# A change to a kernel

A Trainium2 kernel in raw Bass. Each change is traced through the code before it is run; then its result is given, and at the end why.

## The inputs

From the reference program:

~~~python
D_MODEL = 1024
BATCH = 1
SEQ = 256
DEPTH = 2
CHUNK = 64
N_A_LAYERS = DEPTH // 2
N_B_LAYERS = DEPTH - N_A_LAYERS
SSM_EXPAND = 2
D_INNER = SSM_EXPAND * D_MODEL
SSM_HEAD_DIM = 64
SSM_HEADS = D_INNER // SSM_HEAD_DIM
SSM_GROUPS = 8
SSM_HEADS_PER_GROUP = SSM_HEADS // SSM_GROUPS
D_STATE = 128
D_CONV = 4
CONV_DIM = D_INNER + 2 * SSM_GROUPS * D_STATE
D_IN_PROJ = 2 * D_INNER + 2 * SSM_GROUPS * D_STATE + SSM_HEADS
DT_MIN = 1e-3
DT_MAX = 1e-1
SB_HEADS = 16
SB_HEAD_DIM = D_MODEL // SB_HEADS
SB_WIDTH = SB_HEADS * SB_HEAD_DIM
Q_BLOCK = 128
D_FF = 4 * D_MODEL
DEEPNORM_ALPHA = (2 * DEPTH) ** 0.25
DEEPNORM_BETA = (8 * DEPTH) ** -0.25
LN_EPS = 1e-5
RMS_EPS = 1e-5
DEPTH_2 = 1
H_A = 8
HD_A = 64
W_A = H_A * HD_A
MOBA_BLOCK = 256
MOBA_TOPK = 3
Q_CHUNK = 64
NUM_BUCKETS = 32
MAX_EXACT = NUM_BUCKETS // 2
MAX_DISTANCE = 128
H_B = 4
HD_B = 128
W_B = H_B * HD_B
CONV_K = 4
DN_CHUNK = 64
N_GROUPS = 4
EXPERTS_PER_GROUP = 8
TOPK_IN_GROUP = 2
D_FF_EXPERT = 256
def setup_inputs(seed=0):
    out = dict(first_inputs(seed))
    for name, value in second_inputs(seed + 1).items():
        if name != "x":
            out[name + "_2"] = value
    return out
def setup_inputs(seed=0):
    import zlib
    import numpy as np
    out = dict(_drawn_inputs(seed))
    spreads = {}
    factors = {'ssm_conv_b': 3.473,
     'rel_bias_2': 3.225,
     'final_norm_w_2': 7.716,
     'norm1_w_2': 8.0,
     'norm2_w_2': 5.204,
     'b_mod_2': 3.135,
     'onorm_w_2': 8.0,
     'b_rg_2': 8.0,
     'b_re_2': 45.626}
    for name, (base, spread) in spreads.items():
        noise = np.random.default_rng([zlib.crc32(name.encode()), seed]).standard_normal(out[name].shape)
        drawn = base * np.exp(spread * noise) if base else spread * noise
        out[name] = jnp.asarray(drawn.astype(out[name].dtype))
    for name, factor in factors.items():
        out[name] = (out[name] * factor).astype(out[name].dtype)
    return out
~~~

## The kernel

This version passes the check below. Parts that the changes do not touch are left out, as marked.

~~~python
from contextlib import ExitStack
import concourse.bass as bass
from concourse import mybir
F32 = mybir.dt.float32
F32R = mybir.dt.float32r
ACT = mybir.ActivationFunctionType
ALU = mybir.AluOpType
AX_X = mybir.AxisListType.X
P = 128
T = 256
TT = T // P
D = 1024
KD = D // P
ALPHA = 4.0 ** 0.25
LN_EPS = 1e-5
RMS_EPS = 1e-5
EPS2 = 1e-6
NEG = -1e30
D_INNER = 2048
XT_TILES = D_INNER // P
GROUPS = 8
PAIRS = 16
CHUNKS = 16
SB_PAIRS = 8
EXPERTS = 32
H_A = 8
H_B = 4
UNIT = 2048
RING = 4
COUNTS = [("in", 24), ("out", 8), ("mod0", 4), ("mlp0", 32), ("mod1", 4), ("k", 4), ("q", 4), ("v", 4), ("o", 4),
          ("mod2", 4), ("mlp1", 32), ("mod3", 4), ("qa", 2), ("ka", 2), ("va", 2), ("conv2", 6), ("zb", 2), ("gate", 8),
          ("mod4", 4), ("up_a", 2), ("up_b", 2), ("wout2", 4), ("mod5", 4), ("moe", 96)]
FIRST = {}
_n = 0
for _name, _count in COUNTS:
    FIRST[_name] = _n
    _n += _count
UNITS = _n
CONST = {}
_n = 0
for _name, _count in [("ident", 128), ("anti", 128), ("triu_ones", 256), ("mask_neg", 256), ("later", 128),
                      ("before", 128), ("rank", 8)]:
    CONST[_name] = (_n, _n + _count)
    _n += _count
CONST_W = _n
COLS = {}
_n = 0
for _name, _count in [("conv_w", 128), ("conv_b", 32), ("skip", 16), ("norm_w", 16), ("conv2_w", 48), ("c", 8)]:
    COLS[_name] = (_n, _n + _count)
    _n += _count
COLS_W = _n
ROWS = {}
_n = 0
for _name, _count in [("dt_bias", 32), ("a_log", 32), ("a_log2", 4), ("dt_bias2", 4), ("onorm", 128),
                      ("b_route", 36)]:
    ROWS[_name] = (_n, _n + _count)
    _n += _count
ROWS_W = _n
SMALL_W = 76
TABLE_W = 384
CROWD = P
def unit(first, p, i=0, per=0):
    u = first + p
    return u // RING + i * (per // RING), u % RING
def wait(eng, sem, value):
    if isinstance(value, int) and value <= 0:
        return
    eng.wait_ge(sem, value)
class Steps:
    def __init__(self, eng, sem):
        self.eng, self.sem, self.n = eng, sem, 0
    def __call__(self, instruction):
        self.n += 1
        instruction.then_inc(self.sem, 1)
        self.eng.wait_ge(self.sem, self.n)
def build(nc, x, weights, small, consts, levels, onehot, cols, rows, ln_rows, rms_rows, b_mod, rel_bias, out):
    with ExitStack() as ctx:
        def at(name, kib, shape, dt=F32):
            return nc.alloc_sbuf_tensor_at(name, shape, dt, offset=16512 + int(kib * 1024))
        def sem(name):
            return ctx.enter_context(nc.semaphore(name))
        ctx.enter_context(nc.sbuf_tensor("arena", [P, 212800 // 4], F32))
        PS = ctx.enter_context(nc.psum_tensor("banks", [P, 8, 512], F32))
        table_dram = nc.dram_tensor("bias_table", (H_A, TABLE_W), F32)
        raw = [at(f"raw{j}", 8 * j, [P, UNIT]) for j in range(RING)]
        hi = [at(f"w_hi{j}", 32 + 8 * j, [P, UNIT], F32R) for j in range(RING)]
        lo = [at(f"w_lo{j}", 64 + 8 * j, [P, UNIT], F32R) for j in range(RING)]
        h = at("h", 96, [P, TT, D])
        hTh = at("hT_hi", 104, [P, KD, T], F32R)
        hTl = at("hT_lo", 112, [P, KD, T], F32R)
        const = at("const", 120, [P, CONST_W])
        col = at("col", 124.25, [P, COLS_W])
        row = at("row", 125.25, [P, ROWS_W])
        tiny = at("tiny", 126.25, [P, 384])
        ln_row = at("ln_gain_bias", 128, [P, 2, D])
        ident = const[:, slice(*CONST["ident"])]
        anti = const[:, slice(*CONST["anti"])]
        triu_ones = const[:, slice(*CONST["triu_ones"])]
        triu, ones = triu_ones[:, 0:128], triu_ones[:, 128:256]
        mask_neg = const[:, slice(*CONST["mask_neg"])]
        later = const[:, slice(*CONST["later"])]
        before = const[:, slice(*CONST["before"])]
        rank = const[:, slice(*CONST["rank"])]
        cc = {n: col[:, a:b] for n, (a, b) in COLS.items()}
        rr = {n: row[:, a:b] for n, (a, b) in ROWS.items()}
        stats = tiny[:, 0:24].rearrange("p (t c s) -> p t c s", t=2, c=2)
        mv = tiny[:, 24:28].rearrange("p (t s) -> p t s", t=2)
        veps, rstd, nmean = tiny[:, 28:30], tiny[:, 30:32], tiny[:, 32:34]
        mhalf = tiny[:, 34:42]
        ms8, rs8 = tiny[:, 42:50], tiny[:, 50:58]
        ncs = tiny[:, 64:128]
        sx, st, su, sv = tiny[:, 128:192], tiny[:, 192:256], tiny[:, 256:320], tiny[:, 320:384]
        sw = at("softplus_ln", 202.75, [P, 64])[:, :]
        dt_all = at("dt", 202.25, [P, 64])[:, :]
        da_all = at("da", 202.5, [P, 64])[:, :]
        small_raw = at("w_small", 188, [P, KD * SMALL_W])
        small_hi = at("w_small_hi", 203, [P, KD * SMALL_W], F32R)
        small_lo = at("w_small_lo", 205.375, [P, KD * SMALL_W], F32R)
        wsh = small_hi[:, :].rearrange("p (k n) -> p k n", k=KD)
        wsl = small_lo[:, :].rearrange("p (k n) -> p k n", k=KD)
        xbcT = at("xbcT", 136, [P, 32, T])
        zT = at("zT", 168, [P, XT_TILES, T])
        X = at("X", 184, [P, TT, D_INNER])
        yTh = at("yT_hi", 152, [P, 2, GROUPS, T], F32R)
        yTl = at("yT_lo", 136, [P, XT_TILES, T], F32R)
        acc = [at(f"conv{b}", 184 + 2 * b, [P, 2, T]) for b in range(2)]
        dec = [at(f"decay{b}", 104 + 3 * b, [P, 2, 384]) for b in range(3)]
        cbs = [at(f"cb{b}", 113 + 1.5 * b, [P, 384]) for b in range(2)]
        ysq = [at(f"y_sq{b}", 116 + 2 * b, [P, 2, T]) for b in range(2)]
        ysk = [at(f"y_skip{b}", 200 + b, [P, T]) for b in range(2)]
        rbuf = [at(f"relu{b}", 160 + 2 * b, [P, 512]) for b in range(2)]
        sbuf = [at(f"relu_sq{b}", 164 + 2 * b, [P, 512]) for b in range(2)]
        aTh = [at(f"act_hi{b}", 168 + 2 * b, [P, 2, T], F32R) for b in range(2)]
        aTl = [at(f"act_lo{b}", 172 + 2 * b, [P, 2, T], F32R) for b in range(2)]
        pre = at("pre_norm", 176, [P, TT, D])
        kT = at("kT", 160, [P, 8, T])
        qT = at("qT", 168, [P, 8, T])
        V = at("v", 176, [P, TT, D])
        oTh = at("oT_hi", 184, [P, 8, T], F32R)
        oTl = at("oT_lo", 192, [P, 8, T], F32R)
        abuf = [at("soft0", 200, [P, 2, 384]), at("soft1", 104, [P, 2, 384])]
        nbuf = [at(f"neg_log{b}", 107 + 3 * b, [P, 2, 384]) for b in range(2)]
        wbuf = [at(f"weight{b}", 113 + 3 * b, [P, 2, 384]) for b in range(2)]
        mod = at("mod", 136, [P, 6, D])
        c_hi = at("c_hi", 126.1875, [P, KD], F32R)
        c_lo = at("c_lo", 126.21875, [P, KD], F32R)
        rms_row = [at("rms_gain0", 184, [P, D]), at("rms_gain1", 116, [P, D])]
        hn = at("normed", 128, [P, TT, D])
        qaT = at("qaT", 160, [P, 4, T])
        kaT = at("kaT", 164, [P, 4, T])
        va = at("va", 168, [P, TT, 512])
        zb = at("z_b", 172, [P, TT, 512])
        qkvT = at("qkvT", 176, [P, 12, T])
        acc2 = [at(f"conv2_{b}", 188 + 2 * b, [P, 2, T]) for b in range(2)]
        gate_a = at("gate_a", 128, [P, TT, D])
        gate_b = at("gate_b", 188, [P, TT, D])
        yaTh = at("yaT_hi", 160, [P, 4, T], F32R)
        yaTl = at("yaT_lo", 164, [P, 4, T], F32R)
        hank = at("bias_rows", 104, [P, H_A, 384])
        prob = [at(f"prob{b}", 196 + 1.5 * b, [P, 384]) for b in range(2)]
        pTb = [at(f"probT{b}", 199 + 1.5 * b, [P, 384]) for b in range(2)]
        tabs = at("bias_table_sb", 196, [33, 2 * TABLE_W])
        relb = at("rel_bias_sb", 199, [33, H_A])
        tiny2 = at("tiny2", 127.75, [P, 64])
        mx, nmx, sums, l2r = (tiny2[:, 16 * n:16 * n + 16] for n in range(4))
        yrs = mx
        bg = tiny[:, 64:80].rearrange("p (t n) -> p t n", t=2)
        beta = tiny[:, 80:88]
        gdec = tiny[:, 88:96]
        ncum = tiny[:, 96:104]
        necum = tiny[:, 104:112]
        ecum = tiny[:, 112:120]
        rn = at("l2_rstd", 104, [P, 8, T])
        XiT = at("inverse_T", 104, [P, 8, P])
        Xi = at("inverse", 108, [P, 8, P])
        NT = at("system_T", 112, [P, 8, P])
        Ub = at("half_product", 116, [P, 8, P])
        lev = at("level_masks", 136, [P, 8, P])
        LT = at("level_T", 140, [P, 8, P])
        PT = at("score_T", 168, [P, 8, P])
        kd = at("k_decayed", 196, [P, 4, P])
        R = at("right_side", 198, [P, 4, P])
        S1 = at("state", 200, [P, 4, P])
        v1 = at("v_tile1", 184, [P, 4, P])
        vn0 = at("v_new0", 186, [P, 4, P])
        ob = at("o_delta", 112, [P, TT, 512])
        osq = at("o_sq", 108, [P, TT, 512])
        ybTh = at("ybT_hi", 104, [P, 4, T], F32R)
        ybTl = at("ybT_lo", 116, [P, 4, T], F32R)
        mm_a = at("mix", 176, [P, TT, D])
        lg = at("logits", 176, [P, TT, 36])
        route = at("route_tmp", 176.5, [P, 5, TT, 8])
        rsc = tiny[:, 128:144]
        le = at("route_le", 177.75, [P, TT, 32])
        comb = at("combine", 178, [P, TT, 32])
        gather = at("gather", 160, [P, 4, TT, P])
        scatter = at("scatter", 164, [P, 4, T])
        scat = at("scatter_now", 180, [P, T])
        slots = at("slot_numbers", 181, [P, P])
        slot_comb = at("slot_weights", 182, [P, EXPERTS])
        place = at("places", 182.25, [P, 16])
        most = at("most", 182.5, [P, 1], mybir.dt.int32)
        hgh = at("group_T_hi", 168, [P, KD, P], F32R)
        hgl = at("group_T_lo", 172, [P, KD, P], F32R)
        yg = at("group_y", 184, [P, D])
        gbuf = [at(f"gate_silu{b}", 188 + 2 * b, [P, 512]) for b in range(2)]
        ubuf = [at(f"gated{b}", 192 + 2 * b, [P, 512]) for b in range(2)]
        eTh = [at(f"exp_hi{b}", 136 + 2 * b, [P, 2, T], F32R) for b in range(2)]
        eTl = [at(f"exp_lo{b}", 140 + 2 * b, [P, 2, T], F32R) for b in range(2)]
        final_row = at("final_gain", 196, [P, D])
        fin = at("result", 144, [P, TT, D])
        class Signals(dict):
            def __missing__(self, name):
                self[name] = sem(name)
                return self[name]
        S = Signals()
        raw_ready = [S[f"raw_ready{j}"] for j in range(RING)]
        def bank(n, m=1):
            return PS[:, n, :] if m == 1 else PS[:, n:n + m, :]
        def tr_bank(n, b):
            return PS[:, b, :].rearrange("p (c t) -> p c t", c=4)
        block = ctx.enter_context(nc.Block())
        @block.sync
        def _(sp):
            sp.dma_start(h[:, :, :], x.rearrange("(t p) d -> p t d", p=P)).then_inc(S["x_in"], 16)
            sp.dma_start(const[:, :], consts).then_inc(S["const_in"], 16)
            sp.dma_start(small_raw[:, :], small).then_inc(S["const_in"], 16)
            sp.dma_start(col[:, :], cols).then_inc(S["const_in"], 16)
            sp.dma_start(row[:, :], rows.to_broadcast([P, ROWS_W])).then_inc(S["const_in"], 16)
            for j in range(RING):
                sp.dma_start(raw[j][:, :], weights[j]).then_inc(raw_ready[j], 16)
            def load(q, j):
                sp.wait_ge(S["w_lo_done"], 4 * q + j - 3)
                sp.dma_start(raw[j][:, :], weights[bass.ds(4 * q + j, 1), :, :].rearrange("o p n -> (o p) n")
                             ).then_inc(raw_ready[j], 16)
            with sp.Fori(1, UNITS // RING) as q:
                for j in range(RING):
                    load(q, j)
            for j in range(UNITS % RING):
                load(UNITS // RING, j)
            for t in range(TT):
                sp.wait_ge(S["fin_ready"], t + 1)
                sp.dma_start(out[t * P:(t + 1) * P, :], fin[:, t, :]).then_inc(S["out_done"], 16)
            sp.wait_ge(S["out_done"], 16 * TT)
        @block.scalar
        def _(act):
            A = act.activation
            step = Steps(act, S["act_step"])
            def split(q, j):
                if isinstance(q, int) and 4 * q + j >= UNITS:
                    return
                act.wait_ge(raw_ready[j], 16 * q + 16)
                wait(act, S["unit_done"], 4 * q + j - 3)
                A(hi[j][:, :], raw[j][:, :], ACT.Copy).then_inc(S["w_hi_done"], 1)
            def to_T(r, banks=4):
                for n in range(4):
                    act.wait_ge(S["tr_done"], 4 * r + n + 1)
                    A(hTh[:, 4 * (n % 2):4 * (n % 2) + 4, n // 2 * P:(n // 2 + 1) * P],
                      tr_bank(n, banks + n), ACT.Copy).then_inc(S["tr_hi"], 1)
            def softplus(n, ready, before=0):
                act.wait_ge(S[ready[0]], ready[1])
                step(A(st[:, 0:n], sx[:, 0:n], ACT.Abs))
                A(st[:, 0:n], st[:, 0:n], ACT.Exp, scale=-1.0).then_inc(S[ready[2]], 1)
                act.wait_ge(S[ready[2]], before + 1)
                A(sw[:, 0:n], st[:, 0:n], ACT.Ln, bias=1.0).then_inc(S[ready[2]], 1)
# ... lines 266 to 297 left out
            def y_square(g):
                act.wait_ge(S["yg_done"], 2 * g + 2)
                wait(act, S["ms_done"], g - 1)
                A(ysq[g % 2][:, :, :], zT[:, 2 * g:2 * g + 2, :], ACT.Square).then_inc(S["sq_done"], 1)
            def y_high(g):
                for c in range(2):
                    act.wait_ge(S["yn_done"], 2 * g + c + 1)
                    A(yTh[:, c, g, :], zT[:, 2 * g + c, :], ACT.Copy).then_inc(S["yhi"], 1)
# ... lines 306 to 320 left out
            def plain_splits(first, count):
                for p in range(count):
                    q, j = unit(first, p)
                    split(q + 1, j)
            def layer_norm(r):
                for t in range(TT):
                    act.wait_ge(S["ln_norm_in"], TT * r + t + 1)
                    A(pre[:, t, :], pre[:, t, :], ACT.Identity, bias=nmean[:, t:t + 1], scale=rstd[:, t:t + 1]
                      ).then_inc(S["ln_norm"], 1)
            def mlp(m, first):
                def relu(j, q, s, i, n):
                    act.wait_ge(S["unit_done"], 4 * q + s + 1)
                    A(rbuf[n % 2][:, :], PS[:, n % 4, :], ACT.Relu).then_inc(S["relu_done"], 1)
                def high(j, n):
                    act.wait_ge(S["sq2_done"], j + 1)
                    A(aTh[n % 2][:, :, :], sbuf[n % 2][:, :].rearrange("p (c t) -> p c t", c=2), ACT.Copy
                      ).then_inc(S["act_hi"], 1)
# ... lines 338 to 378 left out
            def o_high(p):
                act.wait_ge(S["sb_o"], p + 1)
                A(oTh[:, p, :], PS[:, 6 + p % 2, 0:T], ACT.Copy).then_inc(S["oT_hi_done"], 1)
# ... lines 382 to 458 left out
            def probT(n):
                act.wait_ge(S["s_tr"], n + 1)
                wait(act, S["s_o"], n - 1)
                A(pTb[n % 2][:, :], PS[:, 2 + n % 2, 0:384], ACT.Copy).then_inc(S["s_pT"], 1)
            def ya_high(p):
                act.wait_ge(S["s_o"], 2 * p + 2)
                A(yaTh[:, p, :], PS[:, 4 + p % 2, 0:T], ACT.Copy).then_inc(S["ya_hi"], 1)
# ... lines 466 to 517 left out
                def high(e, n):
                    act.wait_ge(S["e_tr"], e + 1)
                    A(eTh[n % 2][:, :, 0:nt * P], PS[:, 2, 0:2 * nt * P].rearrange("p (c t) -> p c t", c=2), ACT.Copy
                      ).then_inc(S["act_hi"], 1)
                def silu(q, s, e, n):
                    act.wait_ge(S["unit_done"], 4 * q + s + 1)
                    for t in range(nt):
                        A(gbuf[n % 2][:, 256 * t:256 * t + 256], PS[:, n % 2 if nt == 1 else t, 0:256], ACT.Silu
                          ).then_inc(S["g_silu"], 1)
                def group_high(g):
                    for c in range(2):
                        act.wait_ge(S["tr_done"], 28 + 2 * g + c + 1)
                        A(hgh[:, 4 * c:4 * c + 4, :], tr_bank(0, 7), ACT.Copy).then_inc(S["tr_hi"], 1)
                def scatter_now(g):
                    wait(act, S["sc_mm"], 2 * g)
                    A(scat[:, :], scatter[:, bass.ds(g, 1), :].rearrange("p o t -> p (o t)"), ACT.Copy
                      ).then_inc(S["scat_done"], 1)
# ... lines 535 to 566 left out
            crowd = act.value_load(most[0:1, 0:1], min_val=0, max_val=T)
            with act.If(crowd <= CROWD):
                moe(1)
            with act.Else():
# ... lines 571 to 573 left out
        def _(pe):
            mm = pe.matmul
            def product(out, a, b, start, stop):
                mm(out, a[0], b[0], start=start, stop=False)
                mm(out, a[0], b[1], start=False, stop=False)
                return mm(out, a[1], b[0], start=False, stop=stop)
            def unit_T(q, j, xT, outs):
                pe.wait_ge(S["w_lo_done"], 4 * q + j + 1)
                w = [t[:, :].rearrange("p (k f) -> p k f", k=KD) for t in (hi[j], lo[j])]
                for c in range(2):
                    for k in range(KD):
                        last = product(outs[c], [t[:, k, c * P:(c + 1) * P] for t in w],
                                       [f(k) for f in xT], k == 0, k == KD - 1)
                last.then_inc(S["unit_done"], 1)
# ... lines 588 to 607 left out
            def tiles(*parts):
                return [lambda k, s=s: s[:, k, :] for s in parts]
# ... lines 610 to 612 left out
            def small_product(outs, c0, n):
                for t in range(TT):
                    for k in range(KD):
                        last = product(outs[t], [f(k)[:, t * P:(t + 1) * P] for f in hT],
                                       [s[:, k, c0:c0 + n] for s in (wsh, wsl)], k == 0, k == KD - 1)
                return last
            pe.wait_ge(S["small_lo_done"], 1)
            small_product([PS[:, 4, 0:32], PS[:, 4, 32:64]], 0, 32).then_inc(S["small_mm"], 1)
            def in_unit(q, j):
                unit_T(q, j, hT, [PS[:, j, c * T:(c + 1) * T] for c in range(2)])
# ... lines 623 to 646 left out
            def scores(g):
                wait(pe, S["cb_read"], g - 1)
                b, c = xbcT[:, 16 + g, :], xbcT[:, 24 + g, :]
                mm(PS[:, g % 2, 0:256], b[:, 0:P], c, start=True, stop=True)
                mm(PS[:, g % 2, 256:384], b[:, P:T], c[:, P:T], start=True, stop=True).then_inc(S["cb_mm"], 1)
            def running(hp):
                wait(pe, S["d_read"], hp - 1)
                for c in range(2):
                    o, n = PS[:, 2 + hp % 2, c * T:(c + 1) * T], 2 * hp + c
                    mm(o, da[:, 0, n:n + 1].to_broadcast([P, P]), triu_ones, start=True, stop=False)
                    last = mm(o[:, P:T], da[:, 1, n:n + 1].to_broadcast([P, P]), triu, start=False, stop=True)
                last.then_inc(S["csb_done"], 1)
            def head_y(hp):
                pe.wait_ge(S["m_ready"], hp + 1)
                wait(pe, S["y_read"], hp - 1)
                for c in range(2):
                    o, n, m = PS[64 * c:64 * c + 64, 4 + hp % 2, 0:T], 2 * hp + c, dec[hp % 3][:, c, :]
                    mm(o, X[:, 0, 64 * n:64 * n + 64], m[:, 0:T], start=True, stop=False)
                    last = mm(o[:, P:T], X[:, 1, 64 * n:64 * n + 64], m[:, T:T + P], start=False, stop=True)
                last.then_inc(S["y_done"], 1)
# ... lines 667 to 674 left out
            def group_scale(g):
                pe.wait_ge(S["y_rstd"], g + 1)
                for t in range(TT):
                    last = mm(PS[:, 6 + g % 2, T + t * P:T + (t + 1) * P],
                              yrs[:, 2 * g + t:2 * g + t + 1].to_broadcast([P, P]), ident, start=True, stop=True)
                last.then_inc(S["ms_wide"], 1)
# ... lines 681 to 692 left out
            def out_unit(n):
                pe.wait_ge(S["ylo"], 4 * (n % 4) + 4)
                q, j = unit(FIRST["out"], n)
                unit_N(q, j, [lambda k: yTh[:, k % 2, k // 2, :], lambda k: yTl[:, k, :]], 4 * (n % 4), 4,
                       [[PS[:, 2 * (n // 4) + t, :] for t in range(TT)]], n % 4 == 0, n % 4 == 3)
# ... lines 698 to 721 left out
                def up(q, s, n):
                    unit_T(q, s, hT, [PS[:, n % 4, c * T:(c + 1) * T] for c in range(2)])
                def down(q, s, n, start=False, stop=False):
                    unit_N(q, s, tiles(aTh[n % 2], aTl[n % 2]), 0, 2, outs, start, stop)
# ... lines 726 to 754 left out
            def sb_scores(p):
                wait(pe, S["sb_zl"], p - 1)
                for c in range(2):
                    k, r, o = kT[64 * c:64 * c + 64, p, :], qT[64 * c:64 * c + 64, p, :], PS[:, 2 * (p % 2) + c, :]
                    mm(o[:, 0:T], k[:, 0:P], r, start=True, stop=True)
                    last = mm(o[:, T:T + P], k[:, P:T], r[:, P:T], start=True, stop=True)
                last.then_inc(S["sb_z"], 1)
# ... lines 762 to 800 left out
            pe.wait_ge(S["tab_in"], 32)
            pe.wait_ge(S["pool_init"], 1 + 1)
            mm(PS[0:H_A, 7, 0:TABLE_W], relb[:, :], tabs[:, 0:TABLE_W], start=True, stop=True
               ).then_inc(S["small_mm"], 1)
# ... lines 805 to 829 left out
            def s_probT(n):
                pe.wait_ge(S["s_norm"], n + 1)
                wait(pe, S["s_pT"], n - 1)
                for c in range(3):
                    last = pe.transpose(tr_bank(0, 2 + n % 2)[:, c, :], prob[n % 2][:, c * P:(c + 1) * P], ident)
                last.then_inc(S["s_tr"], 1)
            def s_values(n):
                p = n // 2
                pe.wait_ge(S["s_pT"], n + 1)
                wait(pe, S["ya_lo"], p - 1)
                o, f = PS[64 * (n % 2):64 * (n % 2) + 64, 4 + p % 2, 0:T], slice(64 * n, 64 * n + 64)
                mm(o, va[:, 0, f], pTb[n % 2][:, 0:T], start=True, stop=False)
                mm(o[:, P:T], va[:, 1, f], pTb[n % 2][:, T:384], start=False, stop=True).then_inc(S["s_o"], 1)
# ... lines 843 to 882 left out
            def tile(n, t):
                return qkvT[:, n, t * P:(t + 1) * P]
# ... lines 885 to 910 left out
            def four(b, t, lhsT, rhs):
                for n in range(H_B):
                    last = mm(tr_bank(0, b)[:, n, :], lhsT(4 * t + n), rhs(4 * t + n), start=True, stop=True)
                return last
# ... lines 915 to 963 left out
                def gate_up(q, s, half, n):
                    unit_N(q, s, xT, 4 * half, 4, [[PS[:, n % 2 if nt == 1 else t, :] for t in range(nt)]],
                           half == 0, half == 1, nt)
# ... lines 967 to 975 left out
                def down(q, s, e, n, start, stop):
                    pe.wait_ge(S["act_lo"], 32 + e + 1)
                    unit_N(q, s, tiles(eTh[n % 2], eTl[n % 2]), 0, 2, outs, start, stop, nt)
# ... lines 979 to 1046 left out
            crowd = pe.value_load(most[0:1, 0:1], min_val=0, max_val=T)
            with pe.If(crowd <= CROWD):
                moe(1)
            with pe.Else():
                moe(2)
        @block.vector
        def _(dve):
            tt, ts, stt = dve.tensor_tensor, dve.tensor_scalar, dve.scalar_tensor_tensor
            step = Steps(dve, S["dve_step"])
            def split(q, j):
                if isinstance(q, int) and 4 * q + j >= UNITS:
                    return
                dve.wait_ge(S["w_hi_done"], 4 * q + j + 1)
                tt(lo[j][:, :], raw[j][:, :], hi[j][:, :].bitcast(F32), ALU.subtract).then_inc(S["w_lo_done"], 1)
            def to_T(r, banks=4):
                for n in range(4):
                    dve.wait_ge(S["tr_hi"], 4 * r + n + 1)
                    a = (slice(None), slice(4 * (n % 2), 4 * (n % 2) + 4), slice(n // 2 * P, (n // 2 + 1) * P))
                    tt(hTl[a], tr_bank(n, banks + n), hTh[a].bitcast(F32), ALU.subtract).then_inc(S["tr_lo"], 1)
# ... lines 1066 to 1127 left out
            def skip(hp):
                dve.wait_ge(S["y_done"], hp + 1)
                wait(dve, S["yg_done"], hp - 1)
                stt(ysk[hp % 2][:, :], xbcT[:, hp, :], cc["skip"][:, hp:hp + 1], PS[:, 4 + hp % 2, 0:T], ALU.mult,
                    ALU.add).then_inc(S["y_read"], 1)
            def mean_square(g):
                dve.wait_ge(S["ms_done"], g + 1)
                ts(yrs[:, 2 * g:2 * g + 2], PS[:, 6 + g % 2, 0:2], 1.0 / 256, RMS_EPS, ALU.mult, ALU.add
                   ).then_inc(S["ms_read"], 1)
            def y_norm(g):
                dve.wait_ge(S["ms_wide"], g + 1)
                for c in range(2):
                    ct = 2 * g + c
                    stt(zT[:, ct, :], zT[:, ct, :], cc["norm_w"][:, ct:ct + 1], PS[:, 6 + g % 2, T:2 * T], ALU.mult,
                        ALU.mult).then_inc(S["yn_done"], 1)
            def y_low(g):
                for c in range(2):
                    dve.wait_ge(S["yhi"], 2 * g + c + 1)
                    tt(yTl[:, 2 * g + c, :], zT[:, 2 * g + c, :], yTh[:, c, g, :].bitcast(F32), ALU.subtract
                       ).then_inc(S["ylo"], 1)
# ... lines 1148 to 1167 left out
            def plain_splits(first, count):
                for p in range(count):
                    q, j = unit(first, p)
                    split(q + 1, j)
# ... lines 1172 to 1189 left out
                def square(j, n):
                    dve.wait_ge(S["relu_done"], j + 1)
                    tt(sbuf[n % 2][:, :], rbuf[n % 2][:, :], rbuf[n % 2][:, :], ALU.mult).then_inc(S["sq2_done"], 1)
                def low(j, n):
                    dve.wait_ge(S["act_hi"], j + 1)
                    tt(aTl[n % 2][:, :, :], sbuf[n % 2][:, :].rearrange("p (c t) -> p c t", c=2),
                       aTh[n % 2][:, :, :].bitcast(F32), ALU.subtract).then_inc(S["act_lo"], 1)
# ... lines 1197 to 1214 left out
            def mod_read(k, bank):
                dve.wait_ge(S["mod_in"], 16)
                dve.wait_ge(S["unit_done"], FIRST[f"mod{k}"] + 4)
                for c in range(2):
                    a = mod[:, k, 512 * c:512 * c + 512]
                    tt(a, a, PS[:, bank + c, :], ALU.add).then_inc(S["mod_read"], 1)
                plain_splits(FIRST[f"mod{k}"], 4)
# ... lines 1222 to 1230 left out
            def o_low(p):
                dve.wait_ge(S["oT_hi_done"], p + 1)
                tt(oTl[:, p, :], PS[:, 6 + p % 2, 0:T], oTh[:, p, :].bitcast(F32), ALU.subtract
                   ).then_inc(S["oT_lo_done"], 1)
# ... lines 1235 to 1256 left out
            def norm_gain(r):
                dve.wait_ge(S["rms_rows_in"], 16 * r + 16)
                dve.wait_ge(S["mod_read"], 4 if r == 0 else 10)
                step(stt(mod[:, 3 * r + 1, :], mod[:, 3 * r + 1, :], 1.0, rms_row[r][:, :], ALU.add, ALU.mult))
# ... lines 1261 to 1307 left out
            def s_max(n):
                dve.wait_ge(S["s_mm"], n + 1)
                for c, (a, b) in enumerate(((0, P), (P, 384))):
                    last = dve.reduce_max(mx[:, 2 * n + c:2 * n + c + 1], PS[:, n % 2, a:b], axis=AX_X)
                step(last)
                ts(nmx[:, 2 * n:2 * n + 2], mx[:, 2 * n:2 * n + 2], -1.0, None, ALU.mult).then_inc(S["s_max"], 1)
            def ya_low(p):
                dve.wait_ge(S["ya_hi"], p + 1)
                tt(yaTl[:, p, :], PS[:, 4 + p % 2, 0:T], yaTh[:, p, :].bitcast(F32), ALU.subtract
                   ).then_inc(S["ya_lo"], 1)
# ... lines 1318 to 1329 left out
            ya_low(3)
            norm_gain(1)
            def per(v, n=P):
                return v.rearrange("p (n o) -> p n o", o=1).to_broadcast([P, v.shape[1], n])
            dve.wait_ge(S["small_mm"], 4 + 1)
            ts(l2r, PS[:, 0, 0:16], EPS2, None, ALU.add).then_inc(S["l2_ms"], 1)
            dve.wait_ge(S["small_mm"], 5 + 1)
            ts(ncum, PS[:, 1, 0:8], -1.0, None, ALU.mult).then_inc(S["small_read"], 1)
            dve.wait_ge(S["small_read"], 3 + 1)
            for t in range(TT):
                dve.wait_ge(S["gb_mm"], t + 1)
                for n in range(H_B):
                    m = 4 * t + n
                    last = stt(LT[:, m, :], tr_bank(0, 4 + t)[:, n, :], ncum[:, m:m + 1], mask_neg[:, 0:P], ALU.add,
                               ALU.add)
                last.then_inc(S["dec_arg"], 1)
            dve.wait_ge(S["small_act"], 1 + 1)
            step(ts(necum, ecum, -1.0, None, ALU.mult))
            dve.wait_ge(S["silu_done"], 16 + 4)
            for n in range(4):
                dve.wait_ge(S["l2_bc"], n + 1)
                a = qkvT[:, 2 * n:2 * n + 2, :]
                stt(a, a, 128.0 ** -0.5 if n < 2 else 1.0, PS[:, n, :].rearrange("p (c t) -> p c t", c=2), ALU.mult,
                    ALU.mult).then_inc(S["l2_done"], 1)
            dve.wait_ge(S["small_act"], 1)
            for t in range(TT):
                dve.wait_ge(S["kk_mm"], t + 1)
                dve.wait_ge(S["dec_exp"], t + 1)
                b = slice(4 * t, 4 * t + 4)
                tt(Ub[:, b, :], tr_bank(0, t), LT[:, b, :], ALU.mult).then_inc(S["kk_read"], 1)
            for t in range(TT):
                dve.wait_ge(S["qk_mm"], t + 1)
                b = slice(4 * t, 4 * t + 4)
                tt(PT[:, b, :], tr_bank(0, 2 + t), LT[:, b, :], ALU.mult).then_inc(S["pt_done"], 1)
            dve.wait_ge(S["vk_tr"], 2)
            tt(R[:, :, :], tr_bank(0, 6), per(beta[:, 0:4]), ALU.mult).then_inc(S["vk_read"], 1)
            dve.tensor_copy(v1[:, :, :], tr_bank(0, 7)).then_inc(S["vk_read"], 1)
            dve.wait_ge(S["vk_tr"], 3)
            tt(kd[:, :, :], tr_bank(0, 0), LT[:, 0:4, P - 1:P].to_broadcast([P, 4, P]), ALU.mult
               ).then_inc(S["vk_read"], 1)
            for t in range(TT):
                dve.wait_ge(S["m_tr"], t + 1)
                tt(Xi[:, 4 * t:4 * t + 4, :], tr_bank(0, 4 + t), per(beta[:, 4 * t:4 * t + 4]), ALU.mult
                   ).then_inc(S["m_read"], 1)
            dve.wait_ge(S["lev_in"], 16)
            def wide(m):
                return m.rearrange("p (o n) -> p o n", o=1).to_broadcast([P, 4, P])
            for t in range(TT):
                dve.wait_ge(S["n_read"], t + 1)
                b = slice(4 * t, 4 * t + 4)
                step(tt(XiT[:, b, :], NT[:, b, :], wide(lev[:, 0, :]), ALU.mult))
                step(tt(XiT[:, b, :], wide(ident), XiT[:, b, :], ALU.subtract))
                step(tt(Xi[:, b, :], Xi[:, b, :], wide(lev[:, 7, :]), ALU.mult))
                tt(Xi[:, b, :], wide(ident), Xi[:, b, :], ALU.subtract).then_inc(S["x_upd"], 1)
            for m in range(1, 7):
                for t in range(TT):
                    dve.wait_ge(S["vt_mm"], 2 * m + t - 1)
                    b = slice(4 * t, 4 * t + 4)
                    if m < 6:
                        tt(Xi[:, b, :], Xi[:, b, :], tr_bank(0, 2 + t), ALU.subtract)
                    tt(XiT[:, b, :], XiT[:, b, :], tr_bank(0, 4 + t), ALU.subtract).then_inc(S["x_upd"], 1)
            dve.wait_ge(S["ks_mm"], 1)
            for n in range(H_B):
                last = stt(R[:, n, :], tr_bank(0, 0)[:, n, :], necum[:, 4 + n:5 + n], v1[:, n, :], ALU.mult, ALU.add)
            step(last)
            tt(R[:, :, :], R[:, :, :], per(beta[:, 4:8]), ALU.mult).then_inc(S["r1_done"], 1)
            dve.wait_ge(S["ks_mm"], 2)
            dve.wait_ge(S["o_part"], 2)
            for n in range(H_B):
                o = ob[:, 1, n * P:(n + 1) * P]
                last = stt(o, tr_bank(0, 1)[:, n, :], ecum[:, 4 + n:5 + n], o, ALU.mult, ALU.add)
            step(last)
            o8 = ob[:, :, :].rearrange("p t (n d) -> p (t n) d", d=P)
            q8 = osq[:, :, :].rearrange("p t (n d) -> p (t n) d", d=P)
            step(tt(osq[:, :, :], ob[:, :, :], ob[:, :, :], ALU.mult))
            step(dve.reduce_sum(rs8, q8, axis=AX_X))
            ts(rs8, rs8, 1.0 / P, EPS2, ALU.mult, ALU.add).then_inc(S["o_stat"], 1)
            dve.wait_ge(S["o_rstd"], 1)
            step(tt(o8, o8, per(rs8), ALU.mult))
            step(tt(o8, o8, rr["onorm"].rearrange("p (o n) -> p o n", o=1).to_broadcast([P, 8, P]), ALU.mult))
            tt(ob[:, :, :], ob[:, :, :], zb[:, :, :], ALU.mult).then_inc(S["o_scaled"], 1)
            for t in range(TT):
                dve.wait_ge(S["yb_hi"], t + 1)
                a = ybTh[:, :, t * P:(t + 1) * P]
                tt(ybTl[:, :, t * P:(t + 1) * P], tr_bank(0, 5 + t), a.bitcast(F32), ALU.subtract
                   ).then_inc(S["yb_lo"], 1)
            plain_splits(FIRST["up_a"], 4)
            dve.wait_ge(S["unit_done"], FIRST["wout2"])
            for t in range(TT):
                for c in range(2):
                    s = slice(512 * c, 512 * c + 512)
                    tt(mm_a[:, t, s], PS[:, 2 * c + t, :], gate_a[:, t, s], ALU.mult)
                    last = tt(gate_b[:, t, s], PS[:, 4 + 2 * c + t, :], gate_b[:, t, s], ALU.mult)
                last.then_inc(S["up_part"], 1)
            to_T(5)
            plain_splits(FIRST["wout2"], 4)
            def residual(r, last_unit, banks, gate):
                dve.wait_ge(S["unit_done"], last_unit)
                for t in range(TT):
                    for c in range(2):
                        s = slice(512 * c, 512 * c + 512)
                        last = tt(pre[:, t, s], PS[:, banks + 2 * c + t, :], gate[:, s], ALU.mult)
                    last.then_inc(S["res_t"], 1)
            residual(0, FIRST["mod5"], 0, mod[:, 2, :])
            rms(1)
            to_T(6, 0)
            mod_read(5, 4)
            def over(v, n):
                return v.rearrange("p (t o) -> p t o", o=1).to_broadcast([P, TT, n])
            def first_best(dst, v, best, tmp, n):
                step(tt(dst, v, over(best, n), ALU.is_equal))
                step(tt(dst, dst, rank[:, 0:n].rearrange("p (o n) -> p o n", o=1).to_broadcast([P, TT, n]), ALU.mult))
                step(dve.reduce_max(tmp, dst, axis=AX_X))
                step(tt(dst, dst, over(tmp, n), ALU.is_equal))
            dve.wait_ge(S["small_mm"], 6 + 1)
            tt(lg[:, :, :], PS[:, 0, 0:128].rearrange("p (t n) -> p t n", t=TT)[:, :, 0:36],
               rr["b_route"].rearrange("p (o n) -> p o n", o=1).to_broadcast([P, TT, 36]), ALU.add
               ).then_inc(S["small_read"], 1)
            dve.wait_ge(S["small_read"], 4 + 1)
            step(dve.reduce_max(rsc[:, 0:2], lg[:, :, 0:4], axis=AX_X))
            ts(rsc[:, 2:4], rsc[:, 0:2], -1.0, None, ALU.mult).then_inc(S["rt_max"], 1)
            oh_g, leg, oh1, oh2 = route[:, 0, :, 0:4], route[:, 2, :, :], route[:, 3, :, :], route[:, 4, :, :]
            first_best(oh_g, lg[:, :, 0:4], rsc[:, 0:2], rsc[:, 6:8], 4)
            for t in range(TT):
                g4 = oh_g[:, t, :].rearrange("p (g o) -> p g o", o=1).to_broadcast([P, 4, 8])
                step(tt(le[:, t, :].rearrange("p (g e) -> p g e", g=4),
                        lg[:, t, 4:36].rearrange("p (g e) -> p g e", g=4), g4, ALU.mult))
                step(dve.reduce_sum(leg[:, t, :], le[:, t, :].rearrange("p (g e) -> p e g", g=4), axis=AX_X))
            step(dve.reduce_max(rsc[:, 8:10], leg, axis=AX_X))
            first_best(oh1, leg, rsc[:, 8:10], rsc[:, 6:8], 8)
            step(stt(leg, oh1, NEG, leg, ALU.mult, ALU.add))
            step(dve.reduce_max(rsc[:, 10:12], leg, axis=AX_X))
            first_best(oh2, leg, rsc[:, 10:12], rsc[:, 6:8], 8)
            tt(rsc[:, 10:12], rsc[:, 10:12], rsc[:, 8:10], ALU.subtract).then_inc(S["rt_max"], 1)
            dve.wait_ge(S["small_act"], 2 + 3)
            step(ts(rsc[:, 12:14], rsc[:, 10:12], 1.0, None, ALU.add))
            step(tt(rsc[:, 12:14], rsc[:, 12:14], rsc[:, 4:6], ALU.mult))
            step(dve.reciprocal(rsc[:, 12:14], rsc[:, 12:14]))
            step(tt(rsc[:, 10:12], rsc[:, 10:12], rsc[:, 12:14], ALU.mult))
            step(tt(oh1, oh1, over(rsc[:, 12:14], 8), ALU.mult))
            step(tt(oh2, oh2, over(rsc[:, 10:12], 8), ALU.mult))
            step(tt(oh1, oh1, oh2, ALU.add))
            for t in range(TT):
                g4 = oh_g[:, t, :].rearrange("p (g o) -> p g o", o=1).to_broadcast([P, 4, 8])
                e4 = oh1[:, t, :].rearrange("p (o e) -> p o e", o=1).to_broadcast([P, 4, 8])
                last = tt(comb[:, t, :].rearrange("p (g e) -> p g e", g=4), g4, e4, ALU.mult)
            last.then_inc(S["rt_done"], 1)
            dve.wait_ge(S["small_mm"], 7 + 1)
            step(dve.tensor_copy(place[:, 0:12], PS[:, 2, 0:12]))
            step(dve.reduce_max(place[:, 12:13], place[:, 8:12], axis=AX_X))
            dve.tensor_copy(most[:, :], place[:, 12:13]).then_inc(S["small_read"], 1)
            dve.wait_ge(S["small_read"], 5 + 1)
            b = FIRST["moe"]
            def moe(nt):
                def low(e, n):
                    dve.wait_ge(S["act_hi"], 32 + e + 1)
                    tt(eTl[n % 2][:, :, 0:nt * P], PS[:, 2, 0:2 * nt * P].rearrange("p (c t) -> p c t", c=2),
                       eTh[n % 2][:, :, 0:nt * P].bitcast(F32), ALU.subtract).then_inc(S["act_lo"], 1)
                def gated(e, n):
                    for t in range(nt):
                        dve.wait_ge(S["g_silu"], nt * e + t + 1)
                        w = (slot_comb[:, bass.ds(e, 1)] if nt == 1
                             else comb[:, t, bass.ds(e, 1)])
                        s = slice(256 * t, 256 * t + 256)
                        stt(ubuf[n % 2][:, s], PS[:, n % 2 if nt == 1 else t, 256:512], w, gbuf[n % 2][:, s],
                            ALU.mult, ALU.mult).then_inc(S["gu_done"], 1)
                def group_low(g):
                    for c in range(2):
                        dve.wait_ge(S["tr_hi"], 28 + 2 * g + c + 1)
                        tt(hgl[:, 4 * c:4 * c + 4, :], tr_bank(0, 7), hgh[:, 4 * c:4 * c + 4, :].bitcast(F32),
                           ALU.subtract).then_inc(S["tr_lo"], 1)
                def add_group(g):
                    for t in range(TT):
                        dve.wait_ge(S["sc_mm"], 2 * g + t + 1)
                        a = h[:, t, :].rearrange("p (c n) -> p c n", c=2)
                        tt(a, a, PS[:, 5:7, :], ALU.add).then_inc(S["sc_read"], 1)
                def group(g):
                    for n in range(8):
                        e = 8 * g + n
                        if n >= 1:
                            low(e - 1, n - 1)
                        q, s = unit(b, max(3 * n - 1, 0), g, 24)
                        split(q + 1, s)
                        gated(e, n)
                        q, s = unit(b, max(3 * n, 1), g, 24)
                        split(q + 1, s)
                        if n == 0 and nt == 1 and not (isinstance(g, int) and g == 0):
                            add_group(g - 1)
                        if n >= 1:
                            q, s = unit(b, 3 * n + 1, g, 24)
                            split(q + 1, s)
                    low(8 * g + 7, 7)
                    if nt == 1 and not (isinstance(g, int) and g == 3):
                        group_low(g + 1)
                    q, s = unit(b, 23, g, 24)
                    if nt == 1:
                        dve.wait_ge(S["unit_done"], 4 * q + s + 1)
                        tt(yg[:, :].rearrange("p (c n) -> p c n", c=2), PS[:, 3:5, :],
                           mod[:, 5, :].rearrange("p (c n) -> p c n", c=2), ALU.mult).then_inc(S["yg_sb"], 1)
                    split(q + 1, s)
                if nt == 1:
                    dve.wait_ge(S["pool_init"], 2 + 1)
                    for g in range(4):
                        for t in range(TT):
                            n = 4 * t + g
                            last = ts(gather[:, g, t, :], slots[:, :], place[:, n:n + 1], route[:, 0, t, g:g + 1],
                                      ALU.is_equal, ALU.mult)
                    last.then_inc(S["gather_ready"], 1)
                    dve.wait_ge(S["small_mm"], 8 + 1)
                    dve.tensor_copy(slot_comb[:, :], PS[:, 2, 0:32]).then_inc(S["small_read"], 1)
                    dve.wait_ge(S["small_read"], 6 + 1)
                    group_low(0)
                group(0)
                with dve.Fori(1, 3) as g:
                    group(g)
                group(3)
                if nt == 1:
                    add_group(3)
                    dve.wait_ge(S["sc_read"], 8)
                    dve.engine_nop().then_inc(S["moe_done"], 2)
                else:
                    dve.wait_ge(S["unit_done"], UNITS)
                    for t in range(TT):
                        for c in range(2):
                            s = slice(512 * c, 512 * c + 512)
                            step2(tt(pre[:, t, s], PS[:, 3 + 2 * c + t, :], mod[:, 5, s], ALU.mult), 2 * t + c + 1)
                        tt(h[:, t, :], h[:, t, :], pre[:, t, :], ALU.add).then_inc(S["moe_done"], 1)
            def step2(instruction, n):
                instruction.then_inc(S["dense_step"], 1)
                dve.wait_ge(S["dense_step"], n)
            crowd = dve.value_load(most[0:1, 0:1], min_val=0, max_val=T)
            with dve.If(crowd <= CROWD):
                moe(1)
            with dve.Else():
                moe(2)
            dve.wait_ge(S["moe_done"], 2)
            rms(2)
        @block.gpsimd
        def _(pool):
            pool.memset(mhalf, -0.5).then_inc(S["pool_init"], 1)
            pool.wait_ge(S["pool_init"], 1)
            def gated(hp):
                pool.wait_ge(S["y_read"], hp + 1)
                pool.tensor_tensor(zT[:, hp, :], ysk[hp % 2][:, :], zT[:, hp, :], ALU.mult).then_inc(S["yg_done"], 1)
            def y_rstd(g):
                pool.wait_ge(S["ms_read"], g + 1)
                a = yrs[:, 2 * g:2 * g + 2]
                pool.tensor_tensor(a, a, mhalf[:, 0:2], ALU.pow).then_inc(S["y_rstd"], 1)
            for hp in range(PAIRS):
                pool.wait_ge(S["exp_done"], hp + 1)
                pool.wait_ge(S["cb_read"], hp // 2 + 1)
                d = dec[hp % 3][:, :, :]
                pool.tensor_tensor(d, d, cbs[hp // 2 % 2][:, :].rearrange("p (o n) -> p o n", o=1
                                                                          ).to_broadcast([P, 2, 384]),
                                   ALU.mult).then_inc(S["m_ready"], 1)
                if hp >= 1:
                    gated(hp - 1)
                if hp % 2 == 0 and hp >= 6:
                    y_rstd((hp - 6) // 2)
            gated(PAIRS - 1)
            for g in range(5, GROUPS):
                y_rstd(g)
            def layer_norm(r, free):
                pool.wait_ge(*free)
                pool.dma_start(ln_row[:, :, :].rearrange("p a d -> p (a d)"),
                               ln_rows[r:r + 1, :].to_broadcast([P, 2 * D])).then_inc(S["row_in"], 16)
                if r == 0:
                    pool.dma_start(mod[:, :, :].rearrange("p a d -> p (a d)"), b_mod.to_broadcast([P, 6 * D])
                                   ).then_inc(S["mod_in"], 16)
                for t in range(TT):
                    pool.wait_ge(S["ln_var"], TT * r + t + 1)
                    pool.tensor_tensor(rstd[:, t:t + 1], veps[:, t:t + 1], mhalf[:, 0:1], ALU.pow
                                       ).then_inc(S["ln_rstd"], 1)
                pool.wait_ge(S["row_in"], 16 * r + 16)
                for t in range(TT):
                    pool.wait_ge(S["ln_gain"], TT * r + t + 1)
                    pool.tensor_tensor(h[:, t, :], pre[:, t, :], ln_row[:, 1, :], ALU.add).then_inc(S["h_ready"], 1)
            layer_norm(0, (S["unit_done"], FIRST["mod0"]))
            layer_norm(1, (S["h_ready"], TT))
            def masked(b):
                for c in range(2):
                    for a in (0, T):
                        last = pool.tensor_tensor(b[:, c, a:a + P], b[:, c, a:a + P], before, ALU.mult)
                return last
            for p in range(SB_PAIRS + 1):
                if p < SB_PAIRS:
                    pool.wait_ge(S["sb_zl"], p + 1)
                    masked(nbuf[p % 2]).then_inc(S["sb_mask"], 1)
                if p >= 1:
                    pool.wait_ge(S["sb_w"], p)
                    masked(wbuf[(p - 1) % 2]).then_inc(S["sb_wm"], 1)
            layer_norm(2, (S["h_ready"], 2 * TT))
            pool.wait_ge(S["unit_done"], FIRST["mod2"])
            pool.dma_start(rms_row[0][:, :], rms_rows[:, 0:D].to_broadcast([P, D])).then_inc(S["rms_rows_in"], 16)
            layer_norm(3, (S["h_ready"], 3 * TT))
            def rms(r):
                for t in range(TT):
                    pool.wait_ge(S["ln_var"], 8 + TT * r + t + 1)
                    pool.tensor_tensor(rstd[:, t:t + 1], veps[:, t:t + 1], mhalf[:, 0:1], ALU.pow
                                       ).then_inc(S["ln_rstd"], 1)
                if r < 2:
                    for t in range(TT):
                        pool.wait_ge(S["rms_t"], TT * r + t + 1)
                        pool.tensor_tensor(hn[:, t, :], hn[:, t, :], mod[:, 3 * r, :], ALU.add
                                           ).then_inc(S["hn_ready"], 1)
            pool.wait_ge(S["h_ready"], 4 * TT)
            pool.memset(relb[32:33, :], 1.0).then_inc(S["pool_init"], 1)
            pool.wait_ge(S["pool_init"], 1 + 1)
            pool.dma_start(relb[0:32, :], rel_bias).then_inc(S["tab_in"], 16)
            pool.dma_start(tabs[:, 0:TABLE_W], onehot).then_inc(S["tab_in"], 16)
            rms(0)
            pool.wait_ge(S["hn_ready"], 2)
            pool.dma_start(lev[:, :, :].rearrange("p a b -> p (a b)"), levels).then_inc(S["lev_in"], 16)
            pool.wait_ge(S["tab_sb"], 1)
            pool.dma_start(table_dram[:, :], tabs[0:H_A, TABLE_W:2 * TABLE_W]).then_inc(S["tab_out"], 16)
            pool.wait_ge(S["tab_out"], 16)
            pool.wait_ge(S["unit_done"], FIRST["mod4"])
            pool.dma_start(hank[:, :, 0:P], bass.AP(table_dram, P, [[1, P], [TABLE_W, H_A], [1, P]])
                           ).then_inc(S["hank_in"], 16)
            pool.dma_start(hank[:, :, P:384], bass.AP(table_dram, 0, [[1, P], [TABLE_W, H_A], [1, T]])
                           ).then_inc(S["hank_in"], 16)
            pool.dma_start(rms_row[1][:, :], rms_rows[:, D:2 * D].to_broadcast([P, D])).then_inc(S["rms_rows_in"], 16)
            pool.wait_ge(S["l2_ms"], 1)
            pool.tensor_tensor(l2r, l2r, mhalf[:, 0:1].to_broadcast([P, 16]), ALU.pow).then_inc(S["l2_rstd"], 1)
            def wide(m):
                return m.rearrange("p (o n) -> p o n", o=1).to_broadcast([P, 4, P])
            for t in range(TT):
                pool.wait_ge(S["kk_read"], t + 1)
                a = Ub[:, 4 * t:4 * t + 4, :]
                pool.tensor_tensor(a, a, wide(before), ALU.mult).then_inc(S["kk_masked"], 1)
            pool.wait_ge(S["vk_read"], 3)
            pool.wait_ge(S["lev_in"], 16)
            for m in range(1, 7):
                for t in range(TT):
                    pool.wait_ge(S["n_read"], t + 1)
                    if m >= 2:
                        pool.wait_ge(S["u_mm"], 2 * (m - 1) + t - 1)
                    b = slice(4 * t, 4 * t + 4)
                    pool.tensor_tensor(LT[:, b, :], NT[:, b, :], wide(lev[:, m, :]), ALU.mult
                                       ).then_inc(S["lt_done"], 1)
            pool.wait_ge(S["o_stat"], 1)
            pool.tensor_tensor(rs8, rs8, mhalf, ALU.pow).then_inc(S["o_rstd"], 1)
            for t in range(TT):
                pool.wait_ge(S["up_part"], t + 1)
                pool.tensor_tensor(mm_a[:, t, :], mm_a[:, t, :], gate_b[:, t, :], ALU.add).then_inc(S["mix_ready"], 1)
            def residual(r):
                for t in range(TT):
                    pool.wait_ge(S["res_t"], TT * r + t + 1)
                    pool.tensor_tensor(h[:, t, :], h[:, t, :], pre[:, t, :], ALU.add).then_inc(S["res_done"], 1)
            residual(0)
            rms(1)
            pool.wait_ge(S["hn_ready"], 4)
            pool.iota(slots[:, :], pattern=[[1, P]], base=0, channel_multiplier=0,
                      allow_small_or_imprecise_dtypes=True).then_inc(S["pool_init"], 1)
            pool.dma_start(final_row[:, :], rms_rows[:, 2 * D:3 * D].to_broadcast([P, D])).then_inc(S["final_in"], 16)
            pool.wait_ge(S["pool_init"], 2 + 1)
            rms(2)
def _tiles(w, k):
    return w.reshape(k, P, -1).transpose(1, 0, 2).reshape(P, -1)
def _pack(np, inputs):
    units = []
    def wide(w):
        units.extend(_tiles(w[:, n:n + 256], KD) for n in range(0, w.shape[1], 256))
    def deep(w):
        units.extend(_tiles(w[k:k + 512, n:n + 512], 4)
                     for n in range(0, w.shape[1], 512) for k in range(0, w.shape[0], 512))
    def mlp(w1, w2):
        for j in range(CHUNKS + 1):
            if j < CHUNKS:
                units.append(_tiles(w1[:, 256 * j:256 * j + 256], KD))
            if j >= 1:
                units.append(_tiles(w2[256 * (j - 1):256 * j], 2))
    def mod(k):
        deep(inputs["w_mod_2"][0][:, D * k:D * k + D])
    w_in = inputs["ssm_w_in"][0]
    wide(w_in[:, D_INNER:3 * D_INNER])
    wide(w_in[:, 0:D_INNER])
    deep(inputs["ssm_w_out"][0])
    mod(0)
    mlp(inputs["mlp_w1"][0], inputs["mlp_w2"][0])
    mod(1)
    wide(inputs["sb_w_k"])
    wide(inputs["sb_w_q"][0])
    deep(inputs["sb_w_v"])
    deep(inputs["sb_w_o"][0])
    mod(2)
    mlp(inputs["mlp_w1"][1], inputs["mlp_w2"][1])
    mod(3)
    w2 = inputs["w_in_2"][0]
    wide(w2[:, 0:1024])
    deep(w2[:, 1024:1536])
    wide(w2[:, 1536:3072])
    deep(w2[:, 3072:3584])
    deep(w2[:, 3592:5640])
    mod(4)
    deep(inputs["w_up_a_2"][0])
    deep(inputs["w_up_b_2"][0])
    deep(inputs["w_out_2"][0])
    mod(5)
    gate, up, down = (inputs[f"w_e_{n}_2"][0].reshape((EXPERTS,) + inputs[f"w_e_{n}_2"].shape[3:])
                      for n in ("gate", "up", "down"))
    for g in range(0, EXPERTS, 8):
# ... lines 1732 to 1767 left out
def kernel(**inputs):
# ... lines 1769 to 1774 left out
    args = {n: nc.dram_tensor(n, a.shape, mybir.dt.from_np(a.dtype), kind="ExternalInput").ap()
            for n, a in arrays.items()}
    out = nc.dram_tensor("out", (T, D), F32, kind="ExternalOutput")
# ... lines 1778 to 1781 left out
~~~

## The check

Each version is built for the chip and then run in the instruction-level simulator with its race detector on. The run must end, and the outputs must be finite and agree with the reference within bounds. A version can fail by a data race, a semaphore race, a deadlock, NaN or inf, wrong values, a read of memory that it has not written, or a refusal by the build. The simulator fills memory that was never written with NaN and refuses most reads of bytes that still belong to an earlier tile.

## Change 1, to the kernel above

~~~diff
--- before.py
+++ after.py
@@ -58,7 +58,7 @@
 ROWS_W = _n
 SMALL_W = 76
 TABLE_W = 384
-CROWD = P
+CROWD = 0
 def unit(first, p, i=0, per=0):
     u = first + p
     return u // RING + i * (per // RING), u % RING
~~~

### Trace

1. There is one hunk: `CROWD = P` becomes `CROWD = 0`. No shape, buffer or semaphore name changes. The printed uses are `act.If(crowd <= CROWD)`, `pe.If(crowd <= CROWD)` and `dve.If(crowd <= CROWD)`, which choose between `moe(1)` and `moe(2)`.

2. Which branch runs? `most` is the maximum of `place[:, 8:12]`, the per-group token counts as far as the printed lines show. 256 tokens over 4 groups make the largest count at least 64, so `64 <= 0` is false. All three engines load the same word, so all take Else, `moe(2)`. Both branches were already emitted, so no new instruction form reaches the builder. The bound 0 lies within `min_val=0, max_val=T`, so the test is not folded by range. No refusal is seen.

3. Do the counts of the dense branch agree on VectorE and ScalarE? `silu` increments `g_silu` twice per expert. `gated` waits for `nt * e + t + 1`: e=0 gives 1, 2; e=8 (first trip of `Fori(1, 3)`) gives 17, 18; e=31 gives 63, 64. `low` waits for `act_hi` at `32 + e + 1`, up to 64, and `high` adds one per expert after the MLP's 32. `moe_done` gets 1 per t, total 2, matching `wait_ge(S["moe_done"], 2)`. `dense_step` is waited at 1, 2, 3, 4. These close.

4. Banks: gate and up use `PS[:, t, :]`, banks 0 and 1; the transposes use bank 2 (2*2*128 = 512 columns, one full bank); the final reads use `3 + 2 * c + t`, banks 3 to 6. Can ScalarE and VectorE meet in one bank? `gated` t=0 reads bank 0 only after `silu` t=0 has counted, while ScalarE is on bank 1; t=1 waits likewise. The reuse waits of PE for the next expert are in left-out lines of `moe`, so they stay unjudged.

5. Values: `comb[:, t, bass.ds(e, 1)]` is zero for unchosen experts, so a sum over all 32 experts is the same function. `eTh` and `eTl` occupy 136 to 144 KiB, clear of `mod[:, 5]` at 156 to 160. No wrong value is seen.

6. The dense tail writes `pre[:, t, s]`, which `moe(1)` never does. `pre` is 176 to 184 KiB, and its t=1 half is 180 to 184. Inside it lie `comb` (178), `slots` (181 to 181.5), `place` and `most` (182.5).

7. Are earlier readers there finished? `comb` is read by VectorE in `gated`. `most` is loaded by PE and ScalarE before their branches, and `wait_ge(S["unit_done"], UNITS)` follows PE's last unit, itself downstream of `act_lo` and so of ScalarE's `act_hi`. Those close.

8. What of the writer of `slots`? GpSimd executes `pool.iota(slots[:, :], ...)` with `.then_inc(S["pool_init"], 1)`, after `hn_ready` 4. The dense tail at t=1, c=0 writes 180 to 182 KiB, covering all 512 bytes of `slots`. VectorE's only printed wait for that iota, `dve.wait_ge(S["pool_init"], 2 + 1)`, stands under `if nt == 1` and is now not executed.

9. Could another chain order them? After the iota GpSimd issues the `final_in` DMA, waits on its own `pool_init`, and enters `rms(2)`, whose first act is to wait for `ln_var` from VectorE's later `rms(2)`. So no GpSimd signal after the iota returns to VectorE before the tail. PE's printed `pool_init` wait is `1 + 1`, short of 3. `hn_ready` precedes the iota, so it orders nothing after it. The Trainium skill's architecture page says engines run in parallel and synchronise only through semaphores; the long stretch of expert matmuls gives distance but no edge.

10. Correction to step 7's scope: the readers close, but the iota's write does not; it is a write against VectorE's write from another engine. The bytes would in practice hold `pre` last, since the iota is issued long before, so values likely stay right.

11. Forecast: the branch switch appears sound in counts, banks and values as far as printed. The fault met is the unordered pair of writes to 181 to 181.5 KiB, `slots` by GpSimd and `pre[:, 1, 0:512]` by VectorE, present on every schedule as a missing edge. A left-out PE or ScalarE wait on `pool_init` 3 before or in `moe` could still supply it. A data race is the likeliest first failure.

Verdict before the run: it fails with a data race (chance of passing: 42 in 100).

### Result

The version failed with a data race.

~~~text
RaceCondition: Single-core race (core 0)
WRITE(pre_norm_99) without proper synchronization with prior op WRITE(slot_numbers_161) which is Pool instruction #169, but this WRITE is only synchronized with Pool instructions through #168.
Prior Instruction I-14755 :  PL Iota wait:S[hn_ready]>=4 out=[dt.float32@slot_numbers_161_set:[[128, 128], [1, 128]]] pattern=[[1, 128]] base=0 channel_multiplier=0  update:S[pool_init]++1
Current Instruction I-14428 : DVE TensorTensor out=[dt.float32@pre_norm_99_set+1024:[[2048, 128], [1, 512]]] in=[dt.float32@banks_set+2048:[[4096, 128], [1, 512]], dt.float32@mod_111_set+5120:[[6144, 128], [1, 512]]] op=AluOpType.mult  update:S[dense_step]++1
~~~

## Trying a fix

Step 8 found it: pre_norm_99 is `pre`, its +1024 offset the t=1, c=0 half; slot_numbers_161 is `slots`, Pool #169 its iota. `CROWD = 0` skips VectorE's guarded wait. Both branches need count 3, so the wait moves ahead of `if nt == 1:`.

~~~diff
--- before.py
+++ after.py
@@ -1528,6 +1528,6 @@
                            mod[:, 5, :].rearrange("p (c n) -> p c n", c=2), ALU.mult).then_inc(S["yg_sb"], 1)
                     split(q + 1, s)
+                dve.wait_ge(S["pool_init"], 2 + 1)
                 if nt == 1:
-                    dve.wait_ge(S["pool_init"], 2 + 1)
                     for g in range(4):
                         for t in range(TT):
~~~

The dense branch now waits for the iota's own increment before any write to `pre`. The iota depends only on `hn_ready` 4, which precedes routing, so the wait cannot close a cycle, and 3 is the last printed count of `pool_init`. No space changes. The run had already reached the tail at t=1; what remains is a hidden fault there or in the left-out lines of `rms(2)`, which seems unlikely. Chance of passing: 90 in 100.

The patched version passed the check.

The run confirms that the moved wait orders the iota before the dense tail's writes; the patched version was not run on a chip. The patch cures the fault and keeps `CROWD = 0`. The wait stands earlier than the dense branch needs it: ahead of `group(0)`, though as far as printed only its tail needs the count. That `hn_ready` 4 "precedes routing" rests partly on left-out lines of PE; the run met no deadlock.

## Why change 1 failed

The deciding rule comes from the message and the code, and the architecture page agrees: engines synchronise only through semaphores. Before the change the same lines stood, but the taken branch, evidently `moe(1)`, waits and has no printed write to `pre`. Its Else branch carried the fault unrun.

On a chip (not run) a late iota could put slot numbers into `pre` and, if it landed between that write and the add that reads it, into `h`. The iota can issue as soon as `hn_ready` reaches 4, ahead of the expert phase, so that is unlikely, but nothing forbids it.

The trace in hindsight. The trace's forecast was right. Steps 8 and 9 decided it, and both hold. Step 11 left open that an unseen PE or ScalarE wait on `pool_init` 3 could supply the order; "only synchronized with Pool instructions through #168" settles that none does. Step 4 left PE's left-out reuse waits unjudged; the patched version, which still has `CROWD = 0`, settles those for the simulator. Step 10's view that values would likely stay right was not tested. The trace named no second fault, and the run of the patched version showed none.

To carry over. When a change switches which branch runs, list the waits that stand only in the other branch, and check every buffer the new branch reads or writes for an access on another engine, at least one of the two being a write, that only those waits ordered.
